# A change to a kernel

A Trainium2 kernel in Tile for eight cores. Each change is traced through the code before it is run; then its result is given, and at the end why.

## The inputs

From the reference program:

~~~python
D_MODEL = 1024
BATCH = 1
SEQ = 1024
DEPTH = 1
HEAD_DIM = 64
ROPE_THETA = 10000.0
NORM_EPS = 1e-6
NEG_INF = -1e30
BIG = 1e4
NSA_HEADS = 8
NSA_KV_HEADS = 2
NSA_GROUP = NSA_HEADS // NSA_KV_HEADS
CMP_BLOCK = 32
CMP_STRIDE = 16
CMP_HIDDEN = 256
SLC_BLOCK = 64
SLC_TOPN = 8
SLC_LOCAL = 2
WINDOW = 512
NSA_QCHUNK = 64
DSA_HEADS = 8
IDX_HEADS = 4
IDX_DIM = 64
DSA_TOPK_MAX = 256
DSA_QCHUNK = 128
D_FF = -(-8 * D_MODEL // (3 * 256)) * 256
IN_SPLIT = (
    NSA_HEADS * HEAD_DIM,
    NSA_KV_HEADS * HEAD_DIM,
    NSA_KV_HEADS * HEAD_DIM,
    NSA_KV_HEADS * HEAD_DIM,
    NSA_KV_HEADS * HEAD_DIM,
    NSA_KV_HEADS * HEAD_DIM,
    NSA_KV_HEADS * HEAD_DIM,
    3 * NSA_HEADS,
    DSA_HEADS * HEAD_DIM,
    HEAD_DIM,
    HEAD_DIM,
    IDX_HEADS * IDX_DIM,
    IDX_DIM,
    IDX_HEADS,
    2 * D_MODEL,
)
D_IN = sum(IN_SPLIT)
kernel_name = 'hybrid_nsa_dsa_gated_block'
_drawn_inputs = setup_float32
def setup_float32(seed: int = 0) -> dict:
    key = jax.random.key(0)
    ks = jax.random.split(key, 17)
    f32 = jnp.float32
    def w(k, shape, fan_in):
        return jax.random.normal(k, shape, f32) * fan_in ** -0.5
    def gain(k, shape):
        return 1.0 + 0.05 * jax.random.normal(k, shape, f32)
    return {
        'x': jax.random.normal(ks[0], (BATCH, SEQ, D_MODEL), f32),
        'norm_mix': gain(ks[1], (DEPTH, D_MODEL)),
        'w_in': w(ks[2], (DEPTH, D_MODEL, D_IN), D_MODEL),
        'cmp_pos_k': 0.1 * jax.random.normal(ks[3], (DEPTH, CMP_BLOCK, HEAD_DIM), f32),
        'cmp_w1_k': w(ks[4], (DEPTH, CMP_BLOCK * HEAD_DIM, CMP_HIDDEN), CMP_BLOCK * HEAD_DIM),
        'cmp_w2_k': w(ks[5], (DEPTH, CMP_HIDDEN, HEAD_DIM), CMP_HIDDEN),
        'cmp_pos_v': 0.1 * jax.random.normal(ks[6], (DEPTH, CMP_BLOCK, HEAD_DIM), f32),
        'cmp_w1_v': w(ks[7], (DEPTH, CMP_BLOCK * HEAD_DIM, CMP_HIDDEN), CMP_BLOCK * HEAD_DIM),
        'cmp_w2_v': w(ks[8], (DEPTH, CMP_HIDDEN, HEAD_DIM), CMP_HIDDEN),
        'w_branch_nsa': w(ks[9], (DEPTH, NSA_HEADS * HEAD_DIM, D_MODEL), NSA_HEADS * HEAD_DIM),
        'w_branch_dsa': w(ks[10], (DEPTH, DSA_HEADS * HEAD_DIM, D_MODEL), DSA_HEADS * HEAD_DIM),
        'w_out': w(ks[11], (DEPTH, D_MODEL, D_MODEL), D_MODEL),
        'norm_ffn': gain(ks[12], (DEPTH, D_MODEL)),
        'w_gate': w(ks[13], (DEPTH, D_MODEL, D_FF), D_MODEL),
        'w_up': w(ks[14], (DEPTH, D_MODEL, D_FF), D_MODEL),
        'w_down': w(ks[15], (DEPTH, D_FF, D_MODEL), D_FF),
        'norm_final': gain(ks[16], (D_MODEL,)),
    }
def setup_float32(seed=0):
    import zlib
    import numpy as np
    out = dict(_drawn_inputs(seed))
    spreads = {}
    factors = {'norm_mix': 3.323, 'cmp_pos_k': 8.0, 'cmp_pos_v': 3.856, 'norm_ffn': 3.703}
    for name, (base, spread) in spreads.items():
        noise = np.random.default_rng([zlib.crc32(name.encode()), seed]).standard_normal(out[name].shape)
        drawn = base * np.exp(spread * noise) if base else spread * noise
        out[name] = __import__('jax').numpy.asarray(drawn.astype(out[name].dtype))
    for name, factor in factors.items():
        out[name] = (out[name] * factor).astype(out[name].dtype)
    return out
def setup_inputs():
    return {k: jnp.asarray(v).astype(jnp.bfloat16) for k, v in setup_float32(0).items()}
~~~

## The kernel

This version passes the check below. Parts that the changes do not touch are left out, as marked.

~~~python
import ml_dtypes
import numpy as np
from concourse import bass, mybir
F32 = mybir.dt.float32
F16 = mybir.dt.float16
BF = mybir.dt.bfloat16
U16 = mybir.dt.uint16
I32 = mybir.dt.int32
AF = mybir.ActivationFunctionType
OP = mybir.AluOpType
AX = mybir.AxisListType
NEG = -30000.0
S = 1024
TOPK = 256
def input_shard_spec():
    return {}
def _tables():
    half = 32
    inv = (10000.0 ** (-np.arange(half, dtype=np.float32) / half)).astype(np.float32)
    ang = np.arange(S, dtype=np.float32)[:, None] * inv[None, :]
    cs = np.concatenate([np.cos(ang), np.sin(ang), -np.sin(ang)], axis=1).astype(np.float32)
    t = np.arange(S)[:, None]
    k = np.arange(S)[None, :]
    qtok = np.array([256 * j + 32 * r + i for r in range(8) for j in range(4) for i in range(32)])
    cneg = np.where(k <= t, 0.0, -4.0)[qtok].astype(np.float16)
    n = np.arange(64)[None, :]
    cm = np.where((n * 16 + 31 <= t) & (n < 63), 0.0, -1e30)[qtok].astype(np.float32)
    anyv = (np.arange(S) >= 31)[qtok].astype(np.float32)[:, None]
# ... lines 29 to 33 left out
    add = np.where(~adm, -1e30, np.where(forced, 1e4, 0.0)).astype(np.float32)
    hmr = np.tile((np.arange(4)[None, :] == (np.arange(128) // 32)[:, None]).astype(np.float32), (8, 1))
    io8 = np.tile(np.arange(1, 9, dtype=np.float32)[None, :], (1024, 1))
    small = np.concatenate([cs[qtok], cm, np.concatenate([keep, add], 1)[qtok], anyv, hmr, io8], axis=1)
    kst = np.zeros((8, 64, S), np.float16)
# ... lines 39 to 42 left out
    for r in range(8):
        for i in range(32):
            kst[r, 32 + i] = np.where(np.arange(S) % 256 > 32 * r + i, NEG, 0.0)
# ... lines 46 to 53 left out
    ident = np.eye(128, dtype=np.float16)
# ... lines 55 to 61 left out
    c16 = np.concatenate([ident, e4.reshape(128, 512), par.reshape(128, 128), pick.reshape(128, 128)], axis=1)
    return cs, small.astype(np.float32), cneg, c16, kst.reshape(512, S), qst
def kernel(tc, ins, outs):
# ... lines 65 to 76 left out
    P_ = tc.tile_pool(name="persist", bufs=1)
    W_ = tc.tile_pool(name="wts", bufs=9)
    PS_ = tc.tile_pool(name="ps", bufs=1, space=bass.MemoryType.PSUM)
    AT = tc.tile_pool(name="att", bufs=1, side="right")
    with P_ as sb, W_ as wp, PS_ as ps:
        at = AT.__enter__()
        EP = tc.tile_pool(name="early", bufs=1)
        tp = EP.__enter__()
        dep = mybir.DependencyInfo(mybir.DependencyClass.Sync, mybir.DependencyReason.DATA)
        wq = []
        def wload(view, shape, wp=wp):
# ... lines 88 to 91 left out
            for a, b in ((0, hk), (hk, shape[0])):
# ... lines 93 to 95 left out
                wq.append(d)
            return v
        def big(name="big"):
            return ps.tile([128, 1024], F32, name=name, tag="big", bufs=3)
        def bank(name="st"):
            return big(name)[:, 0:512]
        def trb(shape, dt=F16, name="tr"):
            return ps.tile(shape, dt, name=name, tag="tr", bufs=1)
        def bc(ap, axis, shape):
            return ap.unsqueeze(axis).to_broadcast(shape)
        xk = tp.tile([128, 1024], BF, name="xk", tag="a1")
        xq = sb.tile([128, 1024], BF, name="xq")
        sp.dma_start(out=xk[:], in_=x[bass.ds(pid * 128, 128), :])
        gmix = tp.tile([128, 1024], BF, name="gmix", tag="a2")
# ... lines 110 to 112 left out
        csk = tp.tile([128, 96], F32, name="csk")
        sp.dma_start(out=csk[:], in_=d_cs[bass.ds(pid * 128, 128), :])
        small = sb.tile([128, 205], F32, name="small")
        cneg = at.tile([128, 1024], F16, name="cneg")
        r2 = at.tile([128, 8, 640], F16, name="r2")
        qall = at.tile([128, 6, 512], F16, name="qall")
        qtail = at.tile([128, 2, 256], F16, name="qtail")
        ident = c16[:, 0:128]
# ... lines 121 to 133 left out
        wI = wload(wcols(1816, 2268), (8, 452))
# ... lines 135 to 137 left out
        wK0 = wload(wcols(512, 1024), (8, 512))
        wK1 = wload(wcols(1024, 1304), (8, 280))
# ... lines 140 to 142 left out
        sp.dma_start(out=cneg[:], in_=d_cneg[bass.ds(pid * 128, 128), :])
        for c in range(4):
            sp.dma_start(out=r2[64:128, :, 128 * c:128 * c + 128], in_=d_kst[bass.ds(pid * 64, 64), :].rearrange("p (r t) -> p r t", r=8))
# ... lines 146 to 159 left out
        def rsqrt_(ss, tag, newton):
            y = tp.tile([128, 4], F32, name="rs_y", tag=tag + "y")
            act.activation(out=y[:, 0:1], in_=ss, func=AF.Sqrt, scale=1.0 / 1024, bias=eps[:, 0:1])
            dve.reciprocal(out=y[:, 1:2], in_=y[:, 0:1])
# ... lines 164 to 166 left out
            dve.tensor_scalar(out=v[:], in0=ss, scalar1=1.0 / 1024, scalar2=1e-6, op0=OP.mult, op1=OP.add)
            dve.scalar_tensor_tensor(out=y[:, 2:3], in0=y[:, 1:2], scalar=v[:, 0:1], in1=y[:, 1:2], op0=OP.mult, op1=OP.mult)
            dve.tensor_scalar(out=y[:, 2:3], in0=y[:, 2:3], scalar1=-0.5, scalar2=1.5, op0=OP.mult, op1=OP.add)
            dve.tensor_tensor(out=y[:, 3:4], in0=y[:, 2:3], in1=y[:, 1:2], op=OP.mult)
            return y[:, 3:4]
        def normed(xsrc, g, want_lo, tag):
            junk = tp.tile([128, 1024], BF, name="junk", tag="junk")
            ss = tp.tile([128, 1], F32, name="ss", tag=tag + "ss")
            act.activation(out=junk[:], in_=xsrc, func=AF.Square, accum_out=ss[:])
            xg = tp.tile([128, 1024], F32, name="xg", tag="rl", bufs=2)
            dve.tensor_tensor(out=xg[:], in0=xsrc, in1=g, op=OP.mult)
            r = rsqrt_(ss[:], tag, True)
            hi = tp.tile([128, 1024], F16, name="hi", tag="xhi")
            act.activation(out=hi[:], in_=xg[:], func=AF.Copy, scale=r)
            res = []
            srcs = [hi]
            if want_lo:
                lo = tp.tile([128, 1024], F16, name="lo", tag="xlo")
                dve.scalar_tensor_tensor(out=lo[:], in0=xg[:], scalar=r, in1=hi[:], op0=OP.mult, op1=OP.subtract)
                srcs.append(lo)
            for a, s_ in enumerate(srcs):
                pt = ps.tile([128, 8, 128], F16, name="xT", tag="big", bufs=3)
                for k in range(8):
                    pe.transpose(out=pt[:, k, :], in_=s_[:, 128 * k:128 * k + 128], identity=ident)
                d = tp.tile([128, 8, 128], F16, name="xT%d%s" % (a, tag), tag="xT%d%s" % (a, tag))
                (act.copy if a == 0 else dve.tensor_copy)(out=d[:], in_=pt[:])
                res.append(d)
            return res
        def mm(out, terms, first=True, last=True):
            n = len(terms)
            for i, (l, r_) in enumerate(terms):
                pe.matmul(out, lhsT=l, rhs=r_, start=(first and i == 0), stop=(last and i == n - 1), skip_group_check=True)
        def rope(dst, z, cs, nh):
            t2 = tp.tile([128, 8, 64], F32, name="ropet", tag="ropet", bufs=1)
            c = bc(cs[:, 0:32], 1, [128, nh, 32])
            s_ = bc(cs[:, 32:64], 1, [128, nh, 32])
            m = bc(cs[:, 64:96], 1, [128, nh, 32])
            dve.tensor_tensor(out=dst[:, :, 0:32], in0=z[:, :, 0:32], in1=c, op=OP.mult)
            dve.tensor_tensor(out=dst[:, :, 32:64], in0=z[:, :, 32:64], in1=c, op=OP.mult)
            dve.tensor_tensor(out=t2[:, 0:nh, 0:32], in0=z[:, :, 32:64], in1=m, op=OP.mult)
            dve.tensor_tensor(out=t2[:, 0:nh, 32:64], in0=z[:, :, 0:32], in1=s_, op=OP.mult)
# ... lines 208 to 232 stand in the diff
        dve.tensor_tensor(out=kcp[:, 2:4, :], in0=rk[:, 1:3, :], in1=kcp[:, 0:2, :], op=OP.subtract)
        act.copy(out=kcp[:, 4:6, :], in_=z0[:, 2:4, :])
        ptc = trb([128, 6, 64], F32, name="ptc")
# ... lines 236 to 266 stand in the diff
        mm(zi[:, 256:260], [(qh[:, k, :], wI[:, k, 448:452]) for k in range(8)] + [(ql[:, k, :], wI[:, k, 448:452]) for k in range(8)])
        mm(zi[:, 260:284], [(qh[:, k, :], wK1[:, k, 256:280]) for k in range(8)])
        riq = tp.tile([128, 8, 64], F32, name="riq", tag="rq", bufs=2)
        rope(riq[:, 0:4, :], zi[:, 0:256].rearrange("p (h d) -> p h d", d=64), csq, 4)
        iw = tp.tile([128, 4], F32, name="iw")
        dve.tensor_copy(out=iw[:], in_=zi[:, 256:260])
        th_a = tp.tile([128, 24], F32, name="th_a")
        act.activation(out=th_a[:], in_=zi[:, 260:284], func=AF.Tanh, scale=0.5)
        ga = tp.tile([128, 24], F16, name="ga")
        dve.tensor_scalar(out=ga[:], in0=th_a[:], scalar1=0.5, scalar2=0.5, op0=OP.mult, op1=OP.add)
        iq3 = tp.tile([128, 4, 3, 64], F16, name="iq3")
        dve.tensor_copy(out=iq3[:, :, 0, :], in_=riq[:, 0:4, :])
        dve.tensor_copy(out=iq3[:, :, 1, :], in_=iq3[:, :, 0, :])
        dve.tensor_tensor(out=iq3[:, :, 2, :], in0=riq[:, 0:4, :], in1=iq3[:, :, 0, :], op=OP.subtract)
        iqT = tp.tile([128, 4, 128], F16, name="iqT")
        iqL = tp.tile([64, 4, 128], F16, name="iqL")
        pq = trb([128, 4, 128], name="pq")
        for h in range(4):
            pe.transpose(out=pq[:, h, :], in_=iq3[:, h, 0:2, :].rearrange("p a d -> p (a d)"), identity=ident)
        act.copy(out=iqT[:], in_=pq[:])
        pq2 = trb([64, 4, 128], name="pq2")
# ... lines 288 to 293 stand in the diff
            mm(zq[:], terms)
            rq = tp.tile([128, 8, 64], F32, name="rq", tag="rq", bufs=2)
            rope(rq[:], zq[:].rearrange("p (h d) -> p h d", d=64), csq, 8)
            q16 = tp.tile([128, 8, 64], F16, name="q16", tag="q16", bufs=2)
            act.copy(out=q16[:], in_=rq[:])
            parts = [(q16, 65, "h")]
            if lo:
                qlo = tp.tile([128, 8, 64], F16, name="qlo", tag="qlo")
                dve.tensor_tensor(out=qlo[:], in0=rq[:], in1=q16[:], op=OP.subtract)
                parts.append((qlo, 64, "l"))
            for t_, rows, sfx in parts:
                pt = trb([64, 8, 128], name="pt")
                for h in range(8):
                    pe.transpose(out=pt[:, h, :], in_=t_[:, h, :], identity=ident)
                if lo:
# ... lines 309 to 313 left out
                for g in range(2):
                    act.copy(out=qall[0:64, (0 if lo else 4) + g, :].rearrange("p (j h i) -> p h j i", j=4, h=4),
# ... lines 316 to 318 left out
                    pool.tensor_copy(out=qall[0:64, 2:4, :], in_=qall[0:64, 0:2, :])
        make_q("a", wQa, [(qh[:, k, :], wQa[:, k, :]) for k in range(8)] + [(ql[:, k, :], wQa[:, k, :]) for k in range(8)], True)
        make_q("b", wQb, [(qh[:, k, :], wQb[:, k, :]) for k in range(8)], False)
        qFh, qFl = qTs["Fah"], qTs["Fal"]
        pg = trb([128, 4, 24], F32, name="pg")
        for j in range(4):
            pe.matmul(pg[:, j, :], lhsT=E4[:, 128 * j:128 * j + 128], rhs=ga[:], start=True, stop=True, skip_group_check=True)
        gtmp = tp.tile([128, 24, 4], F32, name="gtmp")
        dve.tensor_tensor(out=gtmp[:], in0=pg[:].rearrange("p j (a h) -> p (j a) h", h=4), in1=bc(hm, 1, [128, 24, 4]), op=OP.mult)
        gsel = at.tile([128, 4, 3, 2], F32, name="gsel")
        dve.tensor_reduce(out=gsel[:].rearrange("p j b g -> p (j b g)"), in_=gtmp[:], axis=AX.X, op=OP.add)
        KO = [0, 256, 768, 1536, 2560]
        KD = at.tile([128, 2560], F16, name="KD")
        pool.memset(KD[64:96, :], 0.0)
# ... lines 333 to 393 stand in the diff
            dve.tensor_scalar(out=need[:], in0=need[:], scalar1=-1.0, scalar2=float(TOPK), op0=OP.mult, op1=OP.add)
            dve.tensor_scalar(out=need[:], in0=need[:], scalar1=8.0, scalar2=None, op0=OP.min)
            o8 = at.tile([128, 8], F32, name="o8")
            th = at.tile([128, 1], F32, name="th")
            dve.scalar_tensor_tensor(out=o8[:], in0=iota8, scalar=need[:, 0:1], in1=t8[:], op0=OP.is_equal, op1=OP.mult, accum_out=th[:])
            dve.tensor_scalar(out=th[:], in0=th[:], scalar1=-2.0, scalar2=None, op0=OP.max)
# ... lines 400 to 405 stand in the diff
            for b in range(2):
                mm(pgm[:, 512 * b:512 * b + 512], [(qh[:, k, :], wG[2 * c + b][:, k, :]) for k in range(8)])
            act.activation(out=sg[:, 1024 * c:1024 * c + 1024], in_=pgm[:], func=AF.Tanh, scale=0.5)
        zst = [at.tile([128, 4, 65], F16, name="zst%d" % a) for a in range(2)]
        for a in range(2):
            pool.memset(zst[a][:], 0.0)
        nblk = [0]
        def keys(kind, kc, j, k0, k1, K):
            if kind == "dsa":
                return KD[0:K, KO[j] + k0:KO[j] + k1]
            return kT[0:K, kc, k0 // 128:k1 // 128, :]
        def pieces(kind, qi, j, k0, k1):
            c = slice(128 * j, 128 * j + 128)
            if kind == "dsa":
# ... lines 420 to 422 left out
            if kind == "win" and j >= 2 and k0 < lo:
                res.append((k0, min(k1, lo), qtail[:, qi, 128 * (j - 2):128 * (j - 2) + 128], 128))
            a, b = max(k0, lo, 0), min(k1, 256 * j)
            if a < b:
                res.append((a, b, qall[0:96, qi, c], 96))
            a, b = max(k0, 256 * j), k1
            if a < b:
                res.append((a, b, qall[:, qi, c], 128))
            return res
        def s_phase(B):
            kind, qi, kc, _ = B
            st = zst[nblk[0] % 2]
            nblk[0] += 1
            t01 = big("s01")
            for j in range(4):
                lo_k = max(0, 256 * (j - 2)) if kind == "win" else 0
                n = 256 * (j + 1) - lo_k
                t, off = (t01, 512 * j) if j < 2 else (big("s%d" % j), 0)
# ... lines 441 to 444 left out
                dve.tensor_reduce(out=st[:, j, 64:65], in_=t[:, off:off + n], axis=AX.X, op=OP.max, negate=True)
            return st
        def r_phase(B, st):
            kind, qi, kc, _ = B
            pr = trb([65, 512], F32, name="pr")
            for j in range(4):
                pe.matmul(pr[:, 128 * j:128 * j + 128], lhsT=st[:, j, :], rhs=ident, start=True, stop=True, skip_group_check=True)
            act.copy(out=qall[64:65, qi, :], in_=pr[64:65, :])
            if kind == "win":
                act.copy(out=qtail[64:65, qi, :], in_=pr[64:65, 256:512])
        def t_phase(B):
            kind, qi, kc, fin = B
            o_ = ps.tile([128, 4, 65], F32, name="o", tag="o", bufs=1)
            def pv(p, j1, pt):
                for e in range(2):
                    for j in range(p, j1):
                        pe.matmul(o_[:, j, :], lhsT=pt[:, e, 128 * (j - p):128 * (j - p) + 128], rhs=V[:, 2 * p + e, kc, :],
                                  start=(p == 0 and e == 0 and j == 0), stop=(p == 3 and e == 1), skip_group_check=True)
            late = None
            for p in range(4):
                j1 = min(4, p + 3) if kind == "win" else 4
                w = 128 * (j1 - p)
                s_ = big("sT").rearrange("p (e c) -> p e c", e=2)
                for e in range(2):
                    kt = 2 * p + e
                    run = []
                    for j in range(p, j1):
                        for k0, k1, q, K in pieces(kind, qi, j, 128 * kt, 128 * kt + 128):
                            run.append((j, q, K))
# ... lines 474 to 484 left out
                pt = at.tile([128, 2, 512], F16, name="pt", tag="pt", bufs=3)
                act.activation(out=pt[:, :, 0:w], in_=s_[:, :, 0:w], func=AF.Exp, scale=0.125)
# ... lines 487 to 491 left out
            rz = at.tile([128, 4], F32, name="rz", tag="rz", bufs=2)
            dve.reciprocal(out=rz[:], in_=o_[:, :, 64])
            fin(o_, rz)
        def fin_nsa(branch, g, last):
            def f(o_, rz):
                dve.tensor_tensor(out=rz[:], in0=rz[:], in1=gsel[:, :, branch, g], op=OP.mult)
                t = at.tile([128, 4, 64], F32, name="ft", tag="ft", bufs=1)
                dve.tensor_tensor(out=t[:], in0=o_[:, :, 0:64], in1=bc(rz[:], 2, [128, 4, 64]), op=OP.mult)
                if last:
                    dve.tensor_tensor(out=oa[:, g, :, :], in0=acc[:, g, :, :], in1=t[:], op=OP.add)
                else:
                    dve.tensor_tensor(out=acc[:, g, :, :], in0=acc[:, g, :, :], in1=t[:], op=OP.add)
            return f
        def fin_dsa(g):
            def f(o_, rz):
                dve.tensor_tensor(out=ob[:, g, :, :], in0=o_[:, :, 0:64], in1=bc(rz[:], 2, [128, 4, 64]), op=OP.mult)
            return f
        def to_T(o, name):
            po_ = bank("poT")
            for g in range(2):
                for j in range(4):
                    for a in range(2):
                        pe.matmul(po_[64 * a:64 * a + 64, :].rearrange("p (c t) -> p c t", c=4)[:, 2 * g:2 * g + 2, 32 * j:32 * j + 32],
                                  lhsT=o[:, g, j, :], rhs=pick[:, a, :], start=True, stop=True, skip_group_check=True)
            d = tp.tile([128, 4, 128], F16, name=name)
            act.copy(out=d[:].rearrange("p c t -> p (c t)"), in_=po_[:])
            return d
        def branch(oT, w, dst, gate):
            py = big("py")
            for c in range(2):
                mm(py[:, 512 * c:512 * c + 512], [(oT[:, k, :], w[:, k, 512 * c:512 * c + 512]) for k in range(4)])
            dve.tensor_tensor(out=dst, in0=py[:], in1=gate, op=OP.mult)
# ... lines 524 to 535 stand in the diff
                mm(pb[:, 2 * a + hc:2 * a + hc + 1], [(w1[a][:, l, 128 * hc:128 * hc + 128], post[:, a, l:l + 1]) for l in range(16)])
        bias = tp.tile([128, 4], F32, name="bias")
        dve.tensor_copy(out=bias[:], in_=pb[:])
        ph = bank("ph")
        for a in range(2):
            for hc in range(2):
                o = ph[:, 128 * (2 * a + hc):128 * (2 * a + hc) + 126]
                terms = []
                for l in range(16):
                    for c0 in ((0, 2) if a == 0 else (4,)):
                        mv = kv[:, c0:c0 + 2, l:l + 8 * 62 + 1:8]
# ... lines 547 to 558 stand in the diff
        dve.tensor_tensor(out=glo[:, :, 0:126], in0=gel[:, 0:2, 0:126], in1=g16[:, 0:2, 0:126], op=OP.subtract)
        pkc = trb([64, 512], F32, name="pkc")
        mm(pkc[:, 0:126], [(w2[:, 0, hc, :], s_[:, hc, 0:126]) for hc in range(2) for s_ in (g16, glo)])
        for g in range(2):
            mm(pkc[0:63, 128 + 64 * g:192 + 64 * g], [(g16[:, 2 + hc, 63 * g:63 * g + 63], w2[:, 1, hc, :]) for hc in range(2)])
        kch = tp.tile([64, 2, 64], F16, name="kch")
        kcl = tp.tile([64, 2, 64], F16, name="kcl")
        pool.memset(kch[:], 0.0)
        pool.memset(kcl[:], 0.0)
        vcs = tp.tile([64, 2, 64], F16, name="vcs")
        pk_ = pkc[:, 0:126].rearrange("p (g n) -> p g n", g=2)
        dve.tensor_copy(out=kch[:, :, 0:63], in_=pk_)
        dve.tensor_tensor(out=kcl[:, :, 0:63], in0=pk_, in1=kch[:, :, 0:63], op=OP.subtract)
        act.copy(out=vcs[0:63, :, :], in_=pkc[0:63, 128:256].rearrange("p (g d) -> p g d", g=2))
        r_phase(BW[0], st0)
        psc = bank("psc")
        for h in range(8):
            g = h // 4
            mm(psc[:, 64 * h:64 * h + 64], [
                (qFh[:, h, :], kch[:, g, :]),
                (qFl[:, h, :], kch[:, g, :]),
                (qFh[:, h, :], kcl[:, g, :])])
        st1 = s_phase(BW[1])
        sc = tp.tile([128, 8, 64], F32, name="sc", tag="xT0k")
        dve.tensor_tensor(out=sc[:], in0=psc[:].rearrange("p (h n) -> p h n", h=8), in1=bc(cmask, 1, [128, 8, 64]), op=OP.add)
# ... lines 584 to 595 stand in the diff
        dve.tensor_scalar(out=zc[:], in0=zc[:], scalar1=anyv, scalar2=None, op0=OP.mult)
        dve.tensor_tensor(out=ec[:], in0=ec[:], in1=bc(zc[:], 2, [128, 8, 64]), op=OP.mult)
        pc16 = tp.tile([128, 8, 64], F16, name="pc16")
        act.copy(out=pc16[:], in_=ec[:])
        next(t0)
        pcs = tp.tile([128, 2, 64], F32, name="pcs")
        for g in range(2):
            dve.tensor_reduce(out=pcs[:, g, :], in_=ec[:, 4 * g:4 * g + 4, :].rearrange("p h n -> p n h"), axis=AX.X, op=OP.add)
        bs = tp.tile([128, 2, 16], F32, name="bs")
        dve.tensor_reduce(out=bs[:], in_=pcs[:].rearrange("p g (j f) -> p g j f", f=4), axis=AX.X, op=OP.add)
        dve.tensor_tensor(out=bs[:, :, 1:16], in0=bs[:, :, 1:16], in1=pcs[:, :, 3:60:4], op=OP.add)
        dve.tensor_tensor(out=bs[:], in0=bs[:], in1=bc(keep, 1, [128, 2, 16]), op=OP.mult)
        dve.tensor_tensor(out=bs[:], in0=bs[:], in1=bc(addc, 1, [128, 2, 16]), op=OP.add)
        selb = tp.tile([128, 2, 16], F32, name="selb")
        m8 = tp.tile([128, 2, 8], F32, name="m8")
        for g in range(2):
            dve.max(out=m8[:, g, :], in_=bs[:, g, :])
            dve.match_replace(out=selb[:, g, :], in_to_replace=m8[:, g, :], in_values=bs[:, g, :], imm_value=-3e38)
# ... lines 614 to 623 stand in the diff
        pT = tp.tile([64, 2, 512], F16, name="pT", tag="xhi")
        for g in range(2):
            act.copy(out=pT[:, g, :].rearrange("p (j h i) -> p h j i", j=4, h=4),
                     in_=ppt[:, 4 * g:4 * g + 4, :].rearrange("p h (j i) -> p h j i", j=4))
        po = bank("po")
        for g in range(2):
            for j in range(4):
                pe.matmul(po[:, 64 * (4 * g + j):64 * (4 * g + j) + 64], lhsT=pT[0:63, g, 128 * j:128 * j + 128], rhs=vcs[0:63, g, :], start=True, stop=True, skip_group_check=True)
        r_phase(BW[1], st1)
        for g in range(2):
            pse = trb([128, 512], F32, name="pse")
            pe.matmul(pse[64:128, :], lhsT=sadd[:, g, :], rhs=E4, start=True, stop=True, skip_group_check=True)
            act.copy(out=qall[64:96, 2 + g, :], in_=pse[64:96, :])
        acc = at.tile([128, 2, 4, 64], F32, name="acc")
        for g in range(2):
            dve.tensor_tensor(out=acc[:, g, :, :], in0=po[:, 256 * g:256 * g + 256].rearrange("p (j d) -> p j d", j=4),
                              in1=bc(gsel[:, :, 0, g], 2, [128, 4, 64]), op=OP.mult)
        gm_chunk(1)
# ... lines 642 to 659 stand in the diff
        tp = LP.__enter__()
        oa = tp.tile([128, 2, 4, 64], F16, name="oa")
        ob = tp.tile([128, 2, 4, 64], F16, name="ob")
        for _ in t_phase(BS[0]):
            pass
        r_phase(BS[1], st3)
        topk()
        for _ in t_phase(BS[1]):
            pass
        st4 = s_phase(BD[0])
        m1 = tp.tile([128, 1024], F16, name="m1")
        oaT = to_T(oa, "oaT")
        branch(oaT, wbr[0], m1[:], sg[:, 0:1024])
        r_phase(BD[0], st4)
        st5 = s_phase(BD[1])
        for _ in t_phase(BD[0]):
            pass
        r_phase(BD[1], st5)
        for _ in t_phase(BD[1]):
            pass
        AT.__exit__(None, None, None)
# ... lines 681 to 684 left out
        dve.tensor_tensor(out=mg[:], in0=m1[:], in1=m2[:], op=OP.add)
        def transposed(src, nk, name):
            d = tp.tile([128, nk, 128], F16, name=name)
            for a in range(0, nk, 4):
                w = min(4, nk - a)
                pt = trb([128, 4, 128], name="ptT")
                for k in range(w):
                    pe.transpose(out=pt[:, k, :], in_=src[:, 128 * (a + k):128 * (a + k) + 128], identity=ident)
                (act.copy if (a // 4) % 2 else dve.tensor_copy)(out=d[:, a:a + w, :], in_=pt[:, 0:w, :])
            return d
        mgT = transposed(mg, 8, "mgT")
        pho = big("pho")
        for c in range(2):
            mm(pho[:, 512 * c:512 * c + 512], [(mgT[:, k, :], wo[k // 4][:, k % 4, 512 * c:512 * c + 512]) for k in range(8)])
        hres = tp.tile([128, 1024], F32, name="hres")
        dve.tensor_tensor(out=hres[:], in0=pho[:], in1=xq[:], op=OP.add)
# ... lines 701 to 706 left out
        act.activation(out=junk2[:], in_=hres[:], func=AF.Square, accum_out=ssh[:])
        hg = tp.tile([128, 1024], BF, name="hg")
        dve.tensor_tensor(out=hg[:], in0=hres[:], in1=gffn[:], op=OP.mult)
# ... lines 710 to 712 left out
        pool.tensor_copy(out=identb[:], in_=ident)
        for a in range(0, 8, 4):
            pt = trb([128, 4, 128], dt=BF, name="pthT")
            for k in range(4):
                pe.transpose(out=pt[:, k, :], in_=hg[:, 128 * (a + k):128 * (a + k) + 128], identity=identb[:])
            (act.copy if a else dve.tensor_copy)(out=hT[:, a:a + 4, :], in_=pt[:])
# ... lines 719 to 723 left out
        for c in range(6):
# ... lines 725 to 727 left out
            pf = big("pf")
            mm(pf[:, 0:n], [(hT[:, k, :], wg[:, k, :]) for k in range(8)])
            mm(pf[:, 512:512 + n], [(hT[:, k, :], wu[:, k, :]) for k in range(8)])
            sl = tp.tile([128, 512], F32, name="sl", tag="sl", bufs=2)
            act.activation(out=sl[:, 0:n], in_=pf[:, 0:n], func=AF.Silu, scale=rh)
            dve.scalar_tensor_tensor(out=ffa[:, 512 * c:512 * c + n], in0=pf[:, 512:512 + n], scalar=rh, in1=sl[:, 0:n], op0=OP.mult, op1=OP.mult)
            pt = trb([128, 4, 128], name="paT")
            for k in range(n // 128):
                pe.transpose(out=pt[:, k, :], in_=ffa[:, 512 * c + 128 * k:512 * c + 128 * k + 128], identity=ident)
            dve.tensor_copy(out=aT[:, 4 * c:4 * c + n // 128, :], in_=pt[:, 0:n // 128, :])
        pd = big("pd")
# ... lines 739 to 749 left out
        dve.tensor_tensor(out=hres[:], in0=pd[:], in1=hres[:], op=OP.add)
        junk = tp.tile([128, 1024], BF, name="junk", tag="junk")
        ssf = tp.tile([128, 1], F32, name="ssf")
        act.activation(out=junk[:], in_=hres[:], func=AF.Square, accum_out=ssf[:])
        rf = rsqrt_(ssf[:], "o", False)
        ov = outs[0][0].rearrange("(j r i) d -> j i r d", j=4, r=8)
        for c in range(2):
            every = tp.tile([128, 8, 512], BF, name="every%d" % c)
            snd = tp.tile([128, 512], BF, name="snd%d" % c)
            dve.scalar_tensor_tensor(out=snd[:], in0=hres[:, 512 * c:512 * c + 512], scalar=rf, in1=gfin[:, 512 * c:512 * c + 512], op0=OP.mult, op1=OP.mult)
            with tc.collective(replica_groups=[list(range(8))], shared_outs=[every[:]], sems=1) as cc:
                (s1,) = cc.sems
                cc.remote_dma_broadcast_einops(every[:], snd[:], remote_sem=s1, repeat="R p f -> S p R f")
                cc.wait_inc(s1, 16, acquire=[every[:]])
            for j in range(4):
                (sp if j % 2 else act).dma_start(out=ov[j][:, :, 512 * c:512 * c + 512], in_=every[32 * j:32 * j + 32, :, :])
        LP.__exit__(None, None, None)
class _null:
    def __enter__(self):
        return self
    def __exit__(self, *a):
        return False
~~~

## The check

Each version is built for the chip and then run in the instruction-level simulator with its race detector on. The run must end, and the outputs must be finite and agree with the reference within bounds. A version can fail by a data race, a semaphore race, a deadlock, NaN or inf, wrong values, a read of memory that it has not written, or a refusal by the build. The simulator fills memory that was never written with NaN and refuses most reads of bytes that still belong to an earlier tile. Tile gives a tile its slot at its first write; tiles of one tag take their slots in the order in which the code first writes them, while other ready work may be reordered; a deadlock over slots is found when the kernel is built. The race detector takes semaphore waits and drains, with what follows from them, as order. Queue order serves between TensorE's matmuls and transposes, except in the row-tile case below; on another engine it does not order a compute instruction's write after an earlier compute instruction's read, whatever the distance. It also counts as data races, when nothing orders them, two engines on one PSUM bank and 32-partition quadrant, reads included; two matmuls from different row tiles of one tiling mode into one bank and quadrant; and two Pool instructions in which different Q7 cores both read or both write the same 16 partitions, the cores being counted from each operand's start partition. A wait on an engine's compute instruction covers its earlier compute instructions. Most reads of SBUF or PSUM bytes last written under another tensor's name are refused, padding included.

## Change 1, to the kernel above

~~~diff
--- before.py
+++ after.py
@@ -208,25 +208,30 @@
             dve.tensor_tensor(out=dst, in0=dst, in1=t2[:, 0:nh, :], op=OP.add)
         kh, kl = normed(xk[:], gmix[:], True, "k")
         zk = big("zk")
-        zk2 = bank("zk2")
-        mm(zk[:, 512:640], [(kh[:, k, :], wI[:, k, 0:128]) for k in range(8)])
-        mm(zk[:, 640:704], [(kh[:, k, :], wI[:, k, 384:448]) for k in range(8)] + [(kl[:, k, :], wI[:, k, 384:448]) for k in range(8)])
-        mm(zk[:, 0:512], [(kh[:, k, :], wK0[:, k, :]) for k in range(8)], last=False)
+        mm(zk[:, 512:576], [(kh[:, k, :], wI[:, k, 384:448]) for k in range(8)] + [(kl[:, k, :], wI[:, k, 384:448]) for k in range(8)])
+        mm(zk[:, 0:256], [(kh[:, k, :], wK0[:, k, 0:256]) for k in range(8)], last=False)
         mm(zk[:, 0:128], [(kl[:, k, :], wK0[:, k, 0:128]) for k in range(8)], first=False)
-        mm(zk2[:, 0:256], [(kh[:, k, :], wK1[:, k, 0:256]) for k in range(8)])
-        send1 = tp.tile([128, 512], F16, name="send1")
+        sendi = tp.tile([128, 128], F16, name="sendi")
+        send1 = tp.tile([128, 384], F16, name="send1")
         send2 = tp.tile([64, 5, 128], F16, name="send2")
         send3 = tp.tile([128, 5, 65], F16, name="send3")
         pool.memset(send3[:, :, 64:65], 1.0)
         rk = tp.tile([128, 8, 64], F32, name="rk", tag="a3")
-        rope(rk[:, 0:1, :], zk[:, 640:704].rearrange("p (h d) -> p h d", d=64), csk[:], 1)
+        rope(rk[:, 0:1, :], zk[:, 512:576].rearrange("p (h d) -> p h d", d=64), csk[:], 1)
         ikp = tp.tile([128, 2, 64], F16, name="ikp")
         dve.tensor_copy(out=ikp[:, 0, :], in_=rk[:, 0, :])
         dve.tensor_tensor(out=ikp[:, 1, :], in0=rk[:, 0, :], in1=ikp[:, 0, :], op=OP.subtract)
         ptk = trb([128, 128], name="ptk")
         pe.transpose(out=ptk[:], in_=ikp[:].rearrange("p a d -> p (a d)"), identity=ident)
-        act.copy(out=send1[:, 0:128], in_=ptk[:])
-        z0 = zk[:, 0:512].rearrange("p (h d) -> p h d", d=64)
+        act.copy(out=sendi[:], in_=ptk[:])
+        ri = at.tile([128, 8, 128], F16, name="ri")
+        r1 = tp.tile([128, 8, 384], F16, name="r1")
+        r3 = at.tile([128, 8, 325], F16, name="r3")
+        CC = tc.collective(replica_groups=[list(range(8))], shared_outs=[ri[:], r1[:], r2[0:64, :, :], r3[:]], sems=4)
+        cc = CC.__enter__()
+        s0, s1, s2, s3 = cc.sems
+        cc.remote_dma_broadcast_einops(ri[:], sendi[:], remote_sem=s0, repeat="R p f -> S p R f")
+        z0 = zk[:, 0:256].rearrange("p (h d) -> p h d", d=64)
         rope(rk[:, 1:3, :], z0[:, 0:2, :], csk[:], 2)
         kcp = tp.tile([128, 6, 64], F16, name="kcp")
         dve.tensor_copy(out=kcp[:, 0:2, :], in_=rk[:, 1:3, :])
@@ -236,31 +241,8 @@
         for c in range(6):
             for a in range(2):
                 pe.matmul(ptc[64 * a:64 * a + 64, c, :], lhsT=kcp[:, c, :], rhs=par[:, a, :], start=True, stop=True, skip_group_check=True)
-        act.copy(out=send1[:, 128:512], in_=ptc[:].rearrange("p c d -> p (c d)"))
-        rope(rk[:, 3:5, :], z0[:, 4:6, :], csk[:], 2)
-        rope(rk[:, 5:7, :], zk2[:, 0:128].rearrange("p (h d) -> p h d", d=64), csk[:], 2)
-        rope(rk[:, 7:8, :], zk[:, 512:576].rearrange("p (h d) -> p h d", d=64), csk[:], 1)
-        k16 = tp.tile([128, 5, 64], F16, name="k16")
-        dve.tensor_copy(out=k16[:], in_=rk[:, 3:8, :])
-        pkt = trb([64, 5, 128], name="pkt")
-        for c in range(5):
-            pe.transpose(out=pkt[:, c, :], in_=k16[:, c, :], identity=ident)
-        act.copy(out=send2[:], in_=pkt[:])
-        act.copy(out=send3[:, 0:2, 0:64], in_=z0[:, 6:8, :])
-        act.copy(out=send3[:, 2:4, 0:64], in_=zk2[:, 128:256].rearrange("p (h d) -> p h d", d=64))
-        act.copy(out=send3[:, 4:5, 0:64], in_=zk[:, 576:640].rearrange("p (h d) -> p h d", d=64))
-        r1 = tp.tile([128, 8, 512], F16, name="r1")
-        r3 = at.tile([128, 8, 325], F16, name="r3")
-        with tc.collective(replica_groups=[list(range(8))], shared_outs=[r1[:], r2[0:64, :, :], r3[:]], sems=3) as cc:
-            s1, s2, s3 = cc.sems
-            cc.remote_dma_broadcast_einops(r1[:], send1[:], remote_sem=s1, repeat="R p f -> S p R f")
-            cc.remote_dma_broadcast_einops(r2[0:64, :, :], send2[:].rearrange("p c f -> p (c f)"), remote_sem=s2, repeat="R p f -> S p R f")
-            cc.remote_dma_broadcast_einops(r3[:], send3[:].rearrange("p c f -> p (c f)"), remote_sem=s3, repeat="R p f -> S p R f")
-            cc.wait_inc(s1, 16, acquire=[r1[:]])
-            cc.wait_inc(s2, 16, acquire=[r2[0:64, :, :]])
-            cc.wait_inc(s3, 16, acquire=[r3[:]])
-        kT = r2[:].rearrange("p r (c t) -> p c r t", c=5)
-        V = r3[:].rearrange("p r (c d) -> p r c d", c=5)
+        act.copy(out=send1[:], in_=ptc[:].rearrange("p c d -> p (c d)"))
+        cc.remote_dma_broadcast_einops(r1[:], send1[:], remote_sem=s1, repeat="R p f -> S p R f")
         qh, ql = normed(xq[:], gmix[:], True, "q")
         zi = bank("zi")
         mm(zi[:, 0:256], [(qh[:, k, :], wI[:, k, 128:384]) for k in range(8)] + [(ql[:, k, :], wI[:, k, 128:384]) for k in range(8)])
@@ -288,6 +270,72 @@
         for h in range(4):
             pe.transpose(out=pq2[:, h, :], in_=iq3[:, h, 2, :], identity=ident)
         act.copy(out=iqL[:], in_=pq2[:])
+        ikT = ri[:]
+        score = at.tile([128, 1024], F32, name="score")
+        for h in range(4):
+            pi = big("pi")
+            for c in range(2):
+                o = pi[:, 512 * c:512 * c + 512]
+                mm(o, [(iqT[:, h, :], ikT[:, 4 * c:4 * c + 4, :]), (iqL[:, h, :], ri[0:64, 4 * c:4 * c + 4, :])])
+            rl = tp.tile([128, 1024], F32, name="rl", tag="rl", bufs=2)
+            act.activation(out=rl[:], in_=pi[:], func=AF.Relu)
+            if h == 0:
+                dve.tensor_scalar(out=score[:], in0=rl[:], scalar1=iw[:, 0:1], scalar2=None, op0=OP.mult)
+            else:
+                dve.scalar_tensor_tensor(out=score[:], in0=rl[:], scalar=iw[:, h:h + 1], in1=score[:], op0=OP.mult, op1=OP.add)
+        ROUNDS = 12
+        ra = at.tile([128, 1], F32, name="ra")
+        dve.tensor_reduce(out=ra[:], in_=score[:], axis=AX.X, op=OP.max, apply_absolute_value=True)
+        dve.tensor_scalar(out=ra[:], in0=ra[:], scalar1=1e-30, scalar2=None, op0=OP.max)
+        dve.reciprocal(out=ra[:], in_=ra[:])
+        sn = at.tile([128, 1024], F32, name="sn")
+        s16 = at.tile([128, 1024], F16, name="s16")
+        dve.scalar_tensor_tensor(out=sn[:], in0=score[:], scalar=ra[:, 0:1], in1=cneg, op0=OP.mult, op1=OP.add)
+        act.copy(out=s16[:], in_=sn[:])
+        HC = 512
+        nbs = [at.tile([128, 1], F32, name="nb", tag="nb", bufs=2)]
+        pool.memset(nbs[0][:], 0.0)
+        sa = score
+        def one_round(k):
+            step = 2.0 ** -(k + 1)
+            t = nbs[-1]
+            sj = at.tile([128, HC], F16, name="sj", tag="sj")
+            sd = at.tile([128, 1024 - HC], F16, name="sd", tag="sd")
+            ca = at.tile([128, 1], F32, name="ca", tag="ca", bufs=2)
+            cd = at.tile([128, 1], F32, name="cd", tag="cd", bufs=2)
+            act.activation(out=sj[:], in_=s16[:, 0:HC], func=AF.Sign, scale=-1.0, bias=t[:, 0:1], accum_out=ca[:])
+            dve.tensor_scalar(out=sd[:], in0=s16[:, HC:1024], scalar1=t[:, 0:1], scalar2=0.0, op0=OP.is_gt, op1=OP.add, accum_out=cd[:])
+            dve.scalar_tensor_tensor(out=cd[:], in0=cd[:], scalar=2.0, in1=ca[:], op0=OP.mult, op1=OP.subtract)
+            dve.tensor_scalar(out=cd[:], in0=cd[:], scalar1=float(2 * TOPK - HC), scalar2=2.0 * step, op0=OP.is_ge, op1=OP.mult)
+            n_ = at.tile([128, 1], F32, name="nb", tag="nb", bufs=2)
+            dve.tensor_scalar(out=n_[:], in0=cd[:], scalar1=-step, scalar2=t[:, 0:1], op0=OP.add, op1=OP.add)
+            nbs.append(n_)
+        zk2 = big("zk2")
+        mm(zk2[:, 512:640], [(kh[:, k, :], wI[:, k, 0:128]) for k in range(8)])
+        mm(zk2[:, 0:256], [(kh[:, k, :], wK0[:, k, 256:512]) for k in range(8)])
+        mm(zk2[:, 256:512], [(kh[:, k, :], wK1[:, k, 0:256]) for k in range(8)])
+        z2 = zk2[:, 0:640].rearrange("p (h d) -> p h d", d=64)
+        rope(rk[:, 3:5, :], z2[:, 0:2, :], csk[:], 2)
+        rope(rk[:, 5:7, :], z2[:, 4:6, :], csk[:], 2)
+        rope(rk[:, 7:8, :], z2[:, 8:9, :], csk[:], 1)
+        k16 = tp.tile([128, 5, 64], F16, name="k16")
+        dve.tensor_copy(out=k16[:], in_=rk[:, 3:8, :])
+        pkt = trb([64, 5, 128], name="pkt")
+        for c in range(5):
+            pe.transpose(out=pkt[:, c, :], in_=k16[:, c, :], identity=ident)
+        act.copy(out=send2[:], in_=pkt[:])
+        act.copy(out=send3[:, 0:2, 0:64], in_=z2[:, 2:4, :])
+        act.copy(out=send3[:, 2:4, 0:64], in_=z2[:, 6:8, :])
+        act.copy(out=send3[:, 4:5, 0:64], in_=z2[:, 9:10, :])
+        cc.remote_dma_broadcast_einops(r2[0:64, :, :], send2[:].rearrange("p c f -> p (c f)"), remote_sem=s2, repeat="R p f -> S p R f")
+        cc.remote_dma_broadcast_einops(r3[:], send3[:].rearrange("p c f -> p (c f)"), remote_sem=s3, repeat="R p f -> S p R f")
+        cc.wait_inc(s0, 16, acquire=[ri[:]])
+        cc.wait_inc(s1, 16, acquire=[r1[:]])
+        cc.wait_inc(s2, 16, acquire=[r2[0:64, :, :]])
+        cc.wait_inc(s3, 16, acquire=[r3[:]])
+        CC.__exit__(None, None, None)
+        kT = r2[:].rearrange("p r (c t) -> p c r t", c=5)
+        V = r3[:].rearrange("p r (c d) -> p r c d", c=5)
         qTs = {}
         def make_q(name, w, terms, lo):
             zq = bank("zq")
@@ -333,61 +381,12 @@
         pool.memset(KD[64:65, :], 1.0)
         for j in range(4):
             pool.tensor_copy(out=KD[0:64, KO[j]:KO[j + 1]].rearrange("p (r t) -> p r t", t=128), in_=kT[0:64, 4, 0:2 * (j + 1), :])
-        ikT = r1[:, :, 0:128]
-        kv = tp.tile([128, 6, 512], F16, name="kv")
-        for c in range(0, 6, 2):
-            dve.tensor_copy(out=kv[:, c:c + 2, :].rearrange("p c (r t) -> p c r t", r=8),
-                            in_=r1[:, :, 128 + 64 * c:256 + 64 * c].rearrange("p r (c t) -> p c r t", c=2))
-        score = at.tile([128, 1024], F32, name="score")
-        for h in range(4):
-            pi = big("pi")
-            for c in range(2):
-                o = pi[:, 512 * c:512 * c + 512]
-                mm(o, [(iqT[:, h, :], ikT[:, 4 * c:4 * c + 4, :]), (iqL[:, h, :], r1[0:64, 4 * c:4 * c + 4, 0:128])])
-            rl = tp.tile([128, 1024], F32, name="rl", tag="rl", bufs=2)
-            act.activation(out=rl[:], in_=pi[:], func=AF.Relu)
-            if h == 0:
-                dve.tensor_scalar(out=score[:], in0=rl[:], scalar1=iw[:, 0:1], scalar2=None, op0=OP.mult)
-            else:
-                dve.scalar_tensor_tensor(out=score[:], in0=rl[:], scalar=iw[:, h:h + 1], in1=score[:], op0=OP.mult, op1=OP.add)
-        ROUNDS = 12
-        ra = at.tile([128, 1], F32, name="ra")
-        dve.tensor_reduce(out=ra[:], in_=score[:], axis=AX.X, op=OP.max, apply_absolute_value=True)
-        dve.tensor_scalar(out=ra[:], in0=ra[:], scalar1=1e-30, scalar2=None, op0=OP.max)
-        dve.reciprocal(out=ra[:], in_=ra[:])
-        sn = at.tile([128, 1024], F32, name="sn")
-        dve.scalar_tensor_tensor(out=sn[:], in0=score[:], scalar=ra[:, 0:1], in1=cneg, op0=OP.mult, op1=OP.add)
-        sj = at.tile([128, 1024], F16, name="sj", tag="sj")
-        nb = at.tile([128, 1], F32, name="nb", tag="nb", bufs=2)
-        pool.memset(nb[:], 0.0)
-        sa = score
-        nbs = [nb]
-        def one_round(k):
-            step = 2.0 ** -(k + 1)
-            cnt = at.tile([128, 1], F32, name="cnt", tag="cnt", bufs=2)
-            act.activation(out=sj[:], in_=sn[:], func=AF.Sign, bias=nbs[-1][:, 0:1], accum_out=cnt[:])
-            d_ = at.tile([128, 1], F32, name="dl", tag="dl", bufs=2)
-            pool.tensor_scalar(out=d_[:], in0=cnt[:], scalar1=float(2 * TOPK - S), scalar2=-2.0 * step, op0=OP.is_ge, op1=OP.mult)
-            n_ = at.tile([128, 1], F32, name="nb", tag="nb", bufs=2)
-            pool.tensor_scalar(out=n_[:], in0=d_[:], scalar1=step, scalar2=nbs[-1][:, 0:1], op0=OP.add, op1=OP.add)
-            nbs.append(n_)
-        def zero_ties():
-            zq_ = tp.tile([128, 1024], F16, name="zeq", tag="a1")
-            dve.tensor_scalar(out=zq_[:], in0=sn[:], scalar1=0.0, scalar2=None, op0=OP.is_equal)
-            zr = tp.tile([128, 1024], F16, name="zrank", tag="a2")
-            dve.tensor_tensor_scan(out=zr[:], data0=zq_[:], data1=zq_[:], initial=0.0, op0=OP.add, op1=OP.max)
-            n0 = at.tile([128, 1], F32, name="n0")
-            zj = tp.tile([128, 1024], F16, name="zj", tag="junk")
-            dve.tensor_scalar(out=zj[:], in0=sn[:], scalar1=0.0, scalar2=0.0, op0=OP.is_gt, op1=OP.add, accum_out=n0[:])
-            dve.tensor_scalar(out=n0[:], in0=n0[:], scalar1=-1.0, scalar2=float(TOPK), op0=OP.mult, op1=OP.add)
-            dve.scalar_tensor_tensor(out=zq_[:], in0=zr[:], scalar=n0[:, 0:1], in1=zq_[:], op0=OP.is_gt, op1=OP.mult)
-            dve.scalar_tensor_tensor(out=sa[:], in0=zq_[:], scalar=-4.0, in1=sn[:], op0=OP.mult, op1=OP.add)
         def topk():
             hi_ = at.tile([128, 1], F32, name="hi_")
-            dve.tensor_scalar(out=hi_[:], in0=nbs[-1][:], scalar1=-1.0, scalar2=2.0 ** -ROUNDS, op0=OP.mult, op1=OP.add)
-            zk_ = at.tile([128, 1024], F16, name="zk_", tag="sj")
+            dve.tensor_scalar(out=hi_[:], in0=nbs[-1][:], scalar1=2.0 ** -ROUNDS, scalar2=None, op0=OP.add)
+            zk_ = at.tile([128, 1024], F16, name="zk_")
             need = at.tile([128, 1], F32, name="need")
-            dve.tensor_scalar(out=zk_[:], in0=sa[:], scalar1=hi_[:, 0:1], scalar2=0.0, op0=OP.is_gt, op1=OP.add, accum_out=need[:])
+            dve.tensor_scalar(out=zk_[:], in0=s16[:], scalar1=hi_[:, 0:1], scalar2=0.0, op0=OP.is_gt, op1=OP.add, accum_out=need[:])
             dve.scalar_tensor_tensor(out=sn[:], in0=zk_[:], scalar=-8.0, in1=sa[:], op0=OP.mult, op1=OP.add)
             t8 = at.tile([128, 8], F32, name="t8")
             dve.max(out=t8[:], in_=sn[:])
@@ -400,6 +399,21 @@
             for j in range(4):
                 a, b = 32 * j, 32 * j + 32
                 dve.tensor_scalar(out=KD[96:128, KO[j]:KO[j + 1]], in0=sa[a:b, 0:256 * (j + 1)], scalar1=th[a:b, 0:1], scalar2=NEG, op0=OP.is_lt, op1=OP.mult)
+        def zero_ties():
+            zq_ = tp.tile([128, 1024], F16, name="zeq", tag="a1")
+            dve.tensor_scalar(out=zq_[:], in0=sn[:], scalar1=0.0, scalar2=None, op0=OP.is_equal)
+            zr = tp.tile([128, 1024], F16, name="zrank", tag="a2")
+            dve.tensor_tensor_scan(out=zr[:], data0=zq_[:], data1=zq_[:], initial=0.0, op0=OP.add, op1=OP.max)
+            n0 = at.tile([128, 1], F32, name="n0")
+            zj = tp.tile([128, 1024], F16, name="zj", tag="junk")
+            dve.tensor_scalar(out=zj[:], in0=sn[:], scalar1=0.0, scalar2=0.0, op0=OP.is_gt, op1=OP.add, accum_out=n0[:])
+            dve.tensor_scalar(out=n0[:], in0=n0[:], scalar1=-1.0, scalar2=float(TOPK), op0=OP.mult, op1=OP.add)
+            dve.scalar_tensor_tensor(out=zq_[:], in0=zr[:], scalar=n0[:, 0:1], in1=zq_[:], op0=OP.is_gt, op1=OP.mult)
+            dve.scalar_tensor_tensor(out=sa[:], in0=zq_[:], scalar=-4.0, in1=sn[:], op0=OP.mult, op1=OP.add)
+        kv = tp.tile([128, 6, 512], F16, name="kv")
+        for c in range(0, 6, 2):
+            dve.tensor_copy(out=kv[:, c:c + 2, :].rearrange("p c (r t) -> p c r t", r=8),
+                            in_=r1[:, :, 64 * c:128 + 64 * c].rearrange("p r (c t) -> p c r t", c=2))
         sg = sb.tile([128, 2048], F16, name="sg")
         def gm_chunk(c):
             pgm = big("pgm")
@@ -524,12 +538,9 @@
         BW = [("win", g, 2 + g, fin_nsa(2, g, False)) for g in range(2)]
         BS = [("slc", 2 + g, g, fin_nsa(1, g, True)) for g in range(2)]
         BD = [("dsa", 4 + g, 4, fin_dsa(g)) for g in range(2)]
-        nr = iter(range(ROUNDS))
-        def rnd(n=1):
-            for _ in range(n):
-                k = next(nr, None)
-                if k is not None:
-                    one_round(k)
+        for k in range(ROUNDS):
+            one_round(k)
+        zero_ties()
         pb = trb([128, 4], F32, name="pb")
         for a in range(2):
             for hc in range(2):
@@ -547,12 +558,10 @@
                         terms.append((w1[a][:, l, 128 * hc:128 * hc + 128], mv))
                 mm(o, terms)
         st0 = s_phase(BW[0])
-        rnd()
         gel = tp.tile([128, 4, 128], F32, name="gel", tag="a3")
         for a in range(4):
             act.activation(out=gel[:, a, 0:126], in_=ph[:, 128 * a:128 * a + 126], func=AF.Gelu_apprx_tanh, bias=bias[:, a:a + 1])
         gm_chunk(0)
-        rnd()
         g16 = tp.tile([128, 4, 128], F16, name="g16")
         dve.tensor_copy(out=g16[:, :, 0:126], in_=gel[:, :, 0:126])
         glo = tp.tile([128, 2, 128], F16, name="glo")
@@ -584,12 +593,10 @@
         mxc = tp.tile([128, 8], F32, name="mxc")
         dve.tensor_reduce(out=mxc[:], in_=sc[:], axis=AX.X, op=OP.max)
         dve.tensor_tensor(out=sc[:], in0=sc[:], in1=bc(mxc[:], 2, [128, 8, 64]), op=OP.subtract)
-        rnd()
         t0 = t_phase(BW[0])
         next(t0)
         ec = tp.tile([128, 8, 64], F32, name="ec", tag="xT1k")
         act.activation(out=ec[:], in_=sc[:], func=AF.Exp, scale=0.125)
-        rnd()
         zc = tp.tile([128, 8], F32, name="zc")
         dve.tensor_reduce(out=zc[:], in_=ec[:], axis=AX.X, op=OP.add)
         dve.reciprocal(out=zc[:], in_=zc[:])
@@ -614,10 +621,8 @@
         sadd = tp.tile([128, 2, 64], F16, name="sadd")
         pool.memset(sadd[:], 0.0)
         dve.tensor_scalar(out=sadd[:, :, 1:17], in0=selb[:], scalar1=-2e38, scalar2=NEG, op0=OP.is_ge, op1=OP.mult)
-        rnd()
         next(t0)
         next(t0)
-        rnd()
         ppt = trb([64, 8, 128], name="ppt")
         for h in range(8):
             pe.transpose(out=ppt[:, h, :], in_=pc16[:, h, :], identity=ident)
@@ -642,18 +647,13 @@
         next(t0, None)
         t1 = t_phase(BW[1])
         next(t1)
-        rnd()
         st2 = s_phase(BS[0])
         next(t1)
-        rnd()
         next(t1)
         r_phase(BS[0], st2)
         next(t1)
-        rnd()
-        zero_ties()
         next(t1, None)
         st3 = s_phase(BS[1])
-        rnd(9)
         dve.tensor_scalar(out=sg[:], in0=sg[:], scalar1=0.5, scalar2=0.5, op0=OP.mult, op1=OP.add)
         EP.__exit__(None, None, None)
         LP = tc.tile_pool(name="late", bufs=1, reuse_waits="tile")
~~~

### Trace

1. The hunks, in the diff's order.
 - Key projections: `zk` now holds 0:256 and 512:576. New `sendi`, and `send1` narrows to 384. New `ri` (at, 2048 bytes a partition); `r1` narrows to 8x384; `r3` moves earlier. A collective `CC` with semaphores s0..s3 is entered by hand, and the `ri` broadcast is issued at once.
 - After `kcp`: the `r1` broadcast is issued; the `with` block and its three waits are removed.
 - After `iqL`: the scores are formed from `ri`, followed by `sn`, `s16`, `one_round`, `zk2` (tag big), `send2`/`send3`, two broadcasts, four `wait_inc` and the exit.
 - `topk` uses `s16` and gives `zk_` its own tag; `zero_ties` and `kv` move.
 - The twelve rounds and `zero_ties` run together before `pb`; the scattered `rnd()` calls go.

2. Are the `zk` and `zk2` columns right? `wK0` columns 0:256 give heads 0..3 of `z0`: compressed K in 0:2 and compressed V in 2:4, as `kcp[:, 4:6, :]` reads them. `zk2[:, 0:256]` takes `wK0` 256:512, so `z2` heads 0:2 and 2:4 are the old `z0` heads 4:6 and 6:8. `zk2[:, 256:512]` takes `wK1` 0:256, giving heads 4:6 and 6:8, the old `zk2` halves. `zk2[:, 512:640]` takes `wI` 0:128, giving heads 8 and 9. The ropes read 0:2, 4:6 and 8:9, and send3 reads 2:4, 6:8 and 9:10. All agree.

3. Do the accumulation groups disturb each other? In the first bank of `zk`, columns 0:256 start and run eight terms; columns 0:128 then add eight more with no start, onto set bits. The second bank has one group, 512:576. In `zk2`, group 256:512 starts after group 0:256 is complete, and the PSUM page of the Trainium skill says that a start clears bits and not data. The sums stay whole.

4. Does tag big (three slots of two banks) form a cycle? `zk` is read by the ropes and by `kcp`, all of which depend on earlier work only. `zi` is read before the four `pi`, each released by its Relu. `zk2` is released by the ropes and `act.copy` into `send3`. No reader of these needs a later big tile. No cycle appears.

5. Is the count in `one_round` right? In the ACT half, `scale=-1.0, bias=t` makes ca equal less minus greater over 512 keys. The DVE half makes cd the greater count. `2*cd - ca >= 2*256 - 512 = 0` is greater count >= 256 when nothing ties. Round 0: t=0, step 0.5, so n_ is +0.5 or -0.5. Round 6: step 2^-7. Round 11: step 2^-12, and `hi_` is `nbs[-1]` + 2^-12. The tag nb has two slots: the write in round k reuses the tile of round k-2's `t`, whose readers ended earlier. The chain closes.

6. Do ties or the fp16 rounding spoil the final threshold? Rounding is monotone, so `s16 > hi_` is an upper set of `sn`; `t8` then ranks the rest by exact `sa`. A tie in the ACT half counts as a half and can move the bracket up by one bin; `need` then grows by the few keys of that bin. For a threshold at zero, `zero_ties` leaves exactly 256 minus the positive count of zeros, and the eighth value is 0. With fewer than 256 legal keys, the floor of -2.0 keeps every legal key. This suspicion closes for ordinary densities.

7. Are the new names written before they are read? `s16` comes from `act.copy`, `zk_` from its own tensor_scalar, and `sendi` from `ptk`. `kv` reads `r1` columns 64c:64c+128 for c = 0, 2, 4, up to 384, which fits, and it stands after all four waits. `sn` is overwritten only in `topk`, after `zero_ties` has read it. These close.

8. Space: the at pool gains `ri` 2048, `s16` 2048 and `zk_` 2048 bytes; `sj` and `sd` together equal the old `sj`. The early pool loses 2048 from `r1`, with `sendi` taking what `send1` gave up. Net growth is about 4 KiB plus small tiles, and the total cannot be formed because allocation lines are left out.

9. Who orders the bytes of `ri`? The writer is `cc.remote_dma_broadcast_einops(ri[:], sendi[:], remote_sem=s0, ...)`, executed on every core, so each core's eight blocks `ri[:, R, :]` are written by the DMAs of eight cores. Arrival is known only through s0. The only line that waits on it is `cc.wait_inc(s0, 16, acquire=[ri[:]])`, and it stands below `zk2`, below both later broadcasts.

10. Who reads `ri`, and where? `ikT = ri[:]` and, in `for h in range(4)`, `mm(o, [(iqT[:, h, :], ikT[:, 4 * c:4 * c + 4, :]), (iqL[:, h, :], ri[0:64, 4 * c:4 * c + 4, :])])`. For h=0, c=0 that reads sender blocks 0..3; for c=1, blocks 4..7; the same through h=3. All sixteen matmuls precede the s0 wait in the code.

11. Could another wait stand in? In the old code `cc.wait_inc(s1, 16, acquire=[r1[:]])` stood before the score matmuls, and that block was removed. Between the `ri` broadcast and the matmuls, the printed lines hold no `wait_inc`. Semaphores that Tile makes for `iqT` and `iqL` cover local ACT and PE work, and say nothing of seven other cores' DMAs. The local broadcast's completion could at most cover this core's own sending. The DMA page of the Trainium skill says that landed data is known only from the full completion count. An acquire later in the trace orders later readers, not earlier ones.

12. What would the early read find? Between broadcast and read stand the `r1` preparation, `normed(xq...)`, the `zi` matmuls, rope and transposes, tens of microseconds against about 2 µs of fixed DMA cost, so the bytes have probably arrived and the values would look right. If they had not, this would be a read of unwritten memory. Either way nothing orders the remote writes and the PE reads.

13. Weighing: columns, groups, slots and the bisection hold. The missing order on `ri` is present on every schedule. It should appear first as a data race between the arriving broadcast and the score matmuls; a read of unwritten bytes or a builder's refusal of an unacquired shared output is the less likely shape.

Verdict before the run: it fails with a data race (chance of passing: 8 in 100).

### Result

The version failed with a data race.

~~~text
concourse.bass_interp.WorkerRaceCondition: Worker process crashed during simulation: 3 (exit code 1), 5 (exit code 1), 6 (exit code 1)
Worker 3 raised bass_rust.RaceCondition: Multi-core race on ri_291: prior op issued by core 2, current op issued by core 2 (detected on core 2)
READ(ri_291) without proper synchronization with prior op WRITE(ri_291) that updates collective_0_88 to 2, but this READ only waited on collective_0_88 >= 0.
Prior Instruction I-297 :  PL RemoteDMABroadcastHostgenTriggerAnt wait:S[monotonic_255]>=R[Pool_monotonic_255_cnt] out=[dt.float16@ri_291_set:[[1024, 128], [1, 1024]]] in=[dt.float16@sendi_273_set:[[128, 128], [1, 128]]] contiguous_bytes=256 remote_sem=101 remote_sem_name=collective_0_88 local_sem_update=SyncUpdate(sync_type='semaphore', id=128, ant_name='DMAHOSTGEN1_88', update_mode='sem-add-imm', update_value=16, update_reg=None) src_stride_d=0 src_stride_i=262144 src_stride_j=0 dst_stride_s=256 dst_stride_i=262144 dst_stride_j=0 dim_i=128 dim_j=1 dst_shared=False cce=0 cce_dtype=0 replica_g [cut]
Current Instruction I-436 :  PE Matmult wait:S[DMAHOSTGEN1_88]>=16 out=[dt.float32@pi_435_set:[[1024, 128], [1, 512]]] in=[dt.float16@ri_291_set:[[1024, 128], [1, 512]], dt.float16@iqT_420_set:[[512, 128], [1, 128]]] start_tensor_calc=True stop_tensor_calc=False tile_size=(128, 128) tile_position=(0, 0) ldweights=False  layer=timed_kernel
Prior Instruction Traceback:
File "kernel.py", line 233, in kernel
cc.remote_dma_broadcast_einops(ri[:], sendi[:], remote_sem=s0, repeat="R p f -> S p R f")
~~~

## Trying a fix

Steps 9 to 11 found this: current I-436, the first score matmul, waits only on the local `DMAHOSTGEN1_88` >= 16 and on `collective_0_88` >= 0, while prior I-297's remote write raises the latter to 2. The acquire of 16 on `s0` must precede `ikT`; `r1`, `r2` and `r3` need none.

~~~diff
--- before.py
+++ after.py
@@ -271,4 +271,5 @@
             pe.transpose(out=pq2[:, h, :], in_=iq3[:, h, 2, :], identity=ident)
         act.copy(out=iqL[:], in_=pq2[:])
+        cc.wait_inc(s0, 16, acquire=[ri[:]])
         ikT = ri[:]
         score = at.tile([128, 1024], F32, name="score")
@@ -330,5 +331,4 @@
         cc.remote_dma_broadcast_einops(r2[0:64, :, :], send2[:].rearrange("p c f -> p (c f)"), remote_sem=s2, repeat="R p f -> S p R f")
         cc.remote_dma_broadcast_einops(r3[:], send3[:].rearrange("p c f -> p (c f)"), remote_sem=s3, repeat="R p f -> S p R f")
-        cc.wait_inc(s0, 16, acquire=[ri[:]])
         cc.wait_inc(s1, 16, acquire=[r1[:]])
         cc.wait_inc(s2, 16, acquire=[r2[0:64, :, :]])
~~~

Eight senders add 2 each, so all score matmuls now wait for 16. The declaration holds no engine, and no tile or space total changes. The other three acquires already precede the first readers of their buffers. Remaining risks are a fault hidden behind this race in the long open collective, or wrong values from the new half-and-half count; the recounted columns and thresholds make both less likely than a pass. Chance of passing: 85 in 100.

The patched version passed the check.

The run confirms that acquiring `ri` earlier ends the race, on the simulator only, since the patched version was not run on a chip. The patch cures the fault and keeps the split broadcast. It gives up only the unsafe freedom of the matmuls to start before arrival. In "must precede `ikT`", the view reads nothing; the line has to precede the first matmul. I-436 carries one printed wait; the other figure, 0, means none. No other printed place needs mending.

## Why change 1 failed

The deciding rule comes from the tools: `wait_inc` by default runs nothing and merely declares a count, and of this core's reads and writes of the acquired buffer only those traced after it wait for that count. Before the change, `cc.wait_inc(s1, 16, acquire=[r1[:]])` stood before these matmuls.

A chip could be harmed too: nothing holds the first matmul until seven peers' blocks have landed, and the DMA page of the Trainium skill says that only the full completion count shows landed data. No run on a chip shows such a stale read.

The trace in hindsight. The forecast was right, and steps 9 to 11 decided it.

Step 5 is false in "the write in round k reuses the tile of round k-2's `t`". With two `nb` slots, round k reads `nbs[k]` and writes `nbs[k+1]` in the slot of `nbs[k-1]`, which is round k-1's `t`. Its readers still come earlier in the chain, so the step's conclusion stands.

Step 12's "tens of microseconds" is a guess; no run shows it. The result settles step 13's doubt: the race is reported rather than an unwritten read or a build refusal. The pass of the patched version settles the doubts about columns and bisection for the simulator and these inputs only.

To carry over. When one collective buffer is split and its broadcast is issued earlier, check that the `wait_inc` acquiring the new buffer is traced before its first reader, since of this core's accesses to that buffer the declaration orders only the later ones. A local send count does not stand in for it: it does not cover the peers' writes, and in the message the matmul on core 2 waited for it and still raced with core 2's own broadcast.
